# A change to a kernel

A Trainium2 kernel in Tile for eight cores. Each change is traced through the code before it is run; then its result is given, and at the end why.

## The inputs

From the reference program:

~~~python
D_MODEL = 1024
BATCH = 1
SEQ = 512
DEPTH = 2
HEAD_DIM = 64
N_HEADS_DSWA = 8
DSWA_GROUPS = ((128, 1), (512, 4), (2048, 16))
N_HEADS_DIFF = 4
DIFF_VDIM = 2 * HEAD_DIM
WIDTH_DSWA = N_HEADS_DSWA * HEAD_DIM
WIDTH_DIFF = N_HEADS_DIFF * DIFF_VDIM
MIX_WIDTH = WIDTH_DSWA + WIDTH_DIFF
IN_SPLITS = (WIDTH_DSWA,) * 4 + (WIDTH_DIFF,) * 4
IN_COLS = sum(IN_SPLITS)
ROPE_THETA = 500000.0
ROPE_DIM = HEAD_DIM // 4
PLE_DIM = 256
Q_BLOCK = 128
RMS_EPS = 1e-6
SUBLN_EPS = 1e-5
kernel_name = "hymba_dswa_diffattn_ple"
_drawn_inputs = setup_float32
def setup_float32(seed: int = 0) -> dict:
    key = jax.random.key(0)
    ks = jax.random.split(key, 16)
    f32 = jnp.float32
    nrm = lambda k, shape, scale: jax.random.normal(k, shape, f32) * scale
    return {
        "x": nrm(ks[0], (BATCH, SEQ, D_MODEL), 1.0),
        "p": nrm(ks[1], (DEPTH, BATCH, SEQ, PLE_DIM), 1.0),
        "attn_norm_gain": 1.0 + nrm(ks[2], (DEPTH, D_MODEL), 0.02),
        "w_in": nrm(ks[3], (DEPTH, D_MODEL, IN_COLS), D_MODEL ** -0.5),
        "w_out": nrm(ks[4], (DEPTH, MIX_WIDTH, D_MODEL), MIX_WIDTH ** -0.5),
        "lambda_q1": nrm(ks[5], (DEPTH, HEAD_DIM), 0.1),
        "lambda_k1": nrm(ks[6], (DEPTH, HEAD_DIM), 0.1),
        "lambda_q2": nrm(ks[7], (DEPTH, HEAD_DIM), 0.1),
        "lambda_k2": nrm(ks[8], (DEPTH, HEAD_DIM), 0.1),
        "subln_gain": 1.0 + nrm(ks[9], (DEPTH, DIFF_VDIM), 0.02),
        "ple_norm_gain": 1.0 + nrm(ks[10], (DEPTH, D_MODEL), 0.02),
        "w_ple_gate": nrm(ks[11], (DEPTH, D_MODEL, D_MODEL), D_MODEL ** -0.5),
        "w_ple": nrm(ks[12], (DEPTH, PLE_DIM, D_MODEL), 0.5 * PLE_DIM ** -0.5),
        "final_norm_gain": 1.0 + nrm(ks[13], (D_MODEL,), 0.02),
    }
def setup_float32(seed=0):
    import zlib
    import numpy as np
    out = dict(_drawn_inputs(seed))
    spreads = {}
    factors = {'attn_norm_gain': 3.275,
     'subln_gain': 6.817,
     'ple_norm_gain': 8.0,
     'final_norm_gain': 2.745}
    for name, (base, spread) in spreads.items():
        noise = np.random.default_rng([zlib.crc32(name.encode()), seed]).standard_normal(out[name].shape)
        drawn = base * np.exp(spread * noise) if base else spread * noise
        out[name] = __import__('jax').numpy.asarray(drawn.astype(out[name].dtype))
    for name, factor in factors.items():
        out[name] = (out[name] * factor).astype(out[name].dtype)
    return out
def setup_inputs():
    return {k: jnp.asarray(v).astype(jnp.bfloat16) for k, v in setup_float32(0).items()}
~~~

## The kernel

This version passes the check below.

~~~python
import math
import ml_dtypes
import numpy as np
import concourse.bass as bass
from concourse import mybir
BF = mybir.dt.bfloat16
HF = mybir.dt.float16
F32 = mybir.dt.float32
ACT = mybir.ActivationFunctionType
OP = mybir.AluOpType
AX = mybir.AxisListType
GROUPS = [list(range(8))]
S, D, L = 512, 1024, 2
NBF = ml_dtypes.bfloat16
def input_shard_spec():
    ax = ("core_a", "core_b", "hbm")
    return {"x": (None, ax, None), "p": (None, None, ax, None)}
def _log_scale():
    best = None
    for m in range(128, 256):
        a = np.float64(m) / 128.0
        b2, b3 = (np.float64(NBF(np.log(c) / a)) for c in (2.0, 3.0))
        err = max(abs(a * b2 - np.log(2.0)), abs(a * b3 - np.log(3.0)))
        if best is None or err < best[0]:
            best = (err, a, b2, b3)
    return best[1:]
def _constants():
    q = np.arange(128)[:, None]
    dist = 384 + q - np.arange(512)[None, :]
    count = (
        ((dist >= 0) & (dist <= 128)).astype(int)
        + ((dist >= 0) & (dist % 4 == 0))
        + ((dist >= 0) & (dist % 16 == 0))
    )
    alpha, b2, b3 = _log_scale()
    mask_a = np.select([count == 1, count == 2, count == 3], [0.0, b2, b3], -1e30)
    tri = np.where(np.arange(128)[None, :] <= q, 0.0, -1e30)
    eye = np.eye(128)
    rot = np.zeros((128, 128))
    inv = 500000.0 ** (-np.arange(8) * (2.0 / 16))
    ang = np.arange(S)[None, :] * inv[:, None]
    cos, sin = np.ones((128, S)), np.zeros((128, S))
    for b in (0, 64):
        for i in range(8):
            rot[b + i + 8, b + i] = -1.0
            rot[b + i, b + i + 8] = 1.0
        for o in (0, 8):
            cos[b + o : b + o + 8] = np.cos(ang)
            sin[b + o : b + o + 8] = np.sin(ang)
    cols = [eye * alpha, rot, tri, mask_a]
    return eye.astype(NBF), np.concatenate(cols, axis=1).astype(NBF), np.concatenate([cos, sin], axis=1).astype(np.float16)
def kernel(tc, ins, outs):
    nc = tc.nc
    out = outs[0]
    c_eye, c_bf, c_hf = _constants()
    eye_d = nc.inline_tensor(c_eye, name="eye_d")
    const_d = nc.inline_tensor(c_bf, name="consts")
    trig_d = nc.inline_tensor(c_hf, name="trig")
    par = np.zeros((8, 128, 2), np.float32)
    for c in range(8):
        par[c, :, c % 2] = 1.0
    par_d = nc.inline_tensor(par, name="parity")
    with (
        tc.sbuf_pool(name="w", bufs=1) as wp,
        tc.sbuf_pool(name="sb", bufs=1) as sb,
        tc.sbuf_pool(name="sm", bufs=4) as sm,
        tc.psum_pool(name="o", bufs=1) as po_,
        tc.psum_pool(name="s", bufs=4) as ps_,
        tc.psum_pool(name="t", bufs=2) as pt_,
        tc.manual_schedule(),
    ):
        pid = nc.partition_id()
        odd = pid % 2
        def ps(shape, dt=F32, name="s"):
            return ps_.tile(shape, dt, name=name, tag="s")
        def pt(shape, dt=F32, name="t"):
            return pt_.tile(shape, dt, name=name, tag="t")
        def warm(n):
            d = pt([128, 512])
            for _ in range(n):
                nc.tensor.matmul(d[:], lhsT=zero[:, 0:128], rhs=zero[:], start=True, stop=True)
        xo = wp.tile([64, D], BF, name="xo")
        nc.sync.dma_start(out=xo[:], in_=ins["x"][0])
        eye = wp.tile([128, 128], BF, name="eye")
        nc.scalar.dma_start(out=eye[:], in_=eye_d[:, :])
        nc.scalar.preload_act_table_set("natural_log_exp_and_others")
        gains_a = wp.tile([16, 128], BF, name="gains_a")
        nc.scalar.dma_start(out=gains_a[:], in_=ins["attn_norm_gain"].rearrange("l (k p) -> (l k) p", p=128))
        cst = wp.tile([128, 896], BF, name="cst")
        nc.scalar.dma_start(out=cst[:], in_=const_d[:, :])
        aeye, rot, tri = (cst[:, 128 * i : 128 * i + 128] for i in range(3))
        mask_a = cst[:, 384:896]
        eye = eye[:]
        wq = [wp.tile([128, 8, 4, 64], BF, name=f"wq{l}") for l in range(L)]
        wv = [wp.tile([128, 8, 192], BF, name=f"wv{l}") for l in range(L)]
        wg = [wp.tile([128, 8, 128], BF, name=f"wg{l}") for l in range(L)]
        wo = [wp.tile([128, 8, D], BF, name=f"wo{l}") for l in range(L)]
        wpg = [wp.tile([128, 8, D], BF, name=f"wpg{l}") for l in range(L)]
        wpl = [wp.tile([128, 2, D], BF, name=f"wpl{l}") for l in range(L)]
        w64 = [ins["w_in"][l].rearrange("(k p) (g c) -> p k g c", p=128, c=64) for l in range(L)]
        def gate(ap):
            nc.gpsimd.memset(ap, 0.0)
        def head_cols(l, g):
            return w64[l][:, :, bass.ds(g, 1), :].rearrange("p k g c -> p k (g c)")
        def load_q(l):
            for i, seg in enumerate((0, 4, 1, 5)):
                nc.sync.dma_start(out=wq[l][:, :, i, :], in_=head_cols(l, 8 * seg + pid))
        def load_vg(l):
            for i, g in enumerate((16 + pid, 49 + pid - odd, 48 + pid - odd)):
                nc.sync.dma_start(out=wv[l][:, :, 64 * i : 64 * i + 64], in_=head_cols(l, g))
            for i, g in enumerate((24 + pid + 32 * odd, 56 + pid - 32 * odd)):
                nc.sync.dma_start(out=wg[l][:, :, 64 * i : 64 * i + 64], in_=head_cols(l, g))
        def load_out(l):
            nc.sync.dma_start(out=wpl[l][:], in_=ins["w_ple"][l].rearrange("(k p) c -> p k c", p=128))
            src = ins["w_out"][l].rearrange("(k p) c -> p k c", p=128)
            for k in range(4):
                nc.sync.dma_start(out=wo[l][:, k, :], in_=src[:, k, :])
            for k in range(4, 8, 2):
                nc.sync.dma_start(out=wo[l][0:64, k : k + 2, :], in_=src[64:128, k : k + 2, :])
                nc.sync.dma_start(out=wo[l][64:128, k : k + 2, :], in_=src[0:64, k : k + 2, :])
            src = ins["w_ple_gate"][l].rearrange("(k p) c -> p k c", p=128)
            for k in range(8):
                nc.sync.dma_start(out=wpg[l][:, k, :], in_=src[:, k, :])
        load_q(0)
        trig = wp.tile([128, 1024], HF, name="trig")
        nc.sync.dma_start(out=trig[:], in_=trig_d[:, :])
        cos, sin = trig[:, 0:512], trig[:, 512:1024]
        gains_b = wp.tile([26, 128], BF, name="gains_b")
        parity = wp.tile([128, 2], F32, name="parity")
        po = wp.tile([64, L, 256], BF, name="po")
        lamv = wp.tile([128, 4, L, 64], BF, name="lamv")
        def load_small():
            nc.gpsimd.dma_start(out=gains_b[0:16, :], in_=ins["ple_norm_gain"].rearrange("l (k p) -> (l k) p", p=128))
            nc.gpsimd.dma_start(out=gains_b[16:24, :], in_=ins["final_norm_gain"].rearrange("(k p) -> k p", p=128))
            nc.gpsimd.dma_start(out=gains_b[24:26, 0:64], in_=ins["subln_gain"][:, 64:128])
            nc.gpsimd.dma_start(out=gains_b[24:26, 64:128], in_=ins["subln_gain"][:, 0:64])
            nc.gpsimd.dma_start(out=parity[:], in_=par_d[bass.ds(pid, 1)].rearrange("a p c -> (a p) c"))
            nc.gpsimd.dma_start(out=po[:], in_=ins["p"].rearrange("l b s d -> s (l b) d"))
            for i, n in enumerate(("lambda_q1", "lambda_k1", "lambda_q2", "lambda_k2")):
                nc.gpsimd.dma_start(out=lamv[:, i], in_=ins[n][:, :].unsqueeze(0).to_broadcast([128, L, 64]))
        ones_d = wp.tile([128, 128], BF, name="ones_d")
        nc.vector.memset(ones_d[:], 1.0 / D)
        ones_v = wp.tile([128, 128], BF, name="ones_v")
        nc.vector.memset(ones_v[:], 1.0 / 128)
        eps = wp.tile([128, 2], F32, name="eps")
        nc.vector.memset(eps[:, 0:1], 1e-6)
        nc.vector.memset(eps[:, 1:2], 1e-5)
        neg1 = wp.tile([128, 1], F32, name="neg1")
        nc.vector.memset(neg1[:], -1.0)
        zero = wp.tile([128, 512], BF, name="zero")
        nc.vector.memset(zero[:], 0.0)
        xt_ps = ps([128, 8, 64], BF)
        for k in range(8):
            nc.tensor.transpose(xt_ps[:, k, :], xo[:, 128 * k : 128 * k + 128], eye[0:64, 0:64])
        h = wp.tile([128, 8, 64], F32, name="h0")
        nc.vector.tensor_copy(out=h[:], in_=xt_ps[:])
        gt = wp.tile([128, 42], F32, name="gt")
        ga_ps = pt([128, 16], BF)
        nc.tensor.transpose(ga_ps[:], gains_a[:], eye[0:16, 0:16])
        nc.vector.tensor_copy(out=gt[:, 0:16], in_=ga_ps[:])
        hn_all = [wp.tile([128, 2, 8, 4, 64], HF, name=f"hn_all{l}") for l in range(L)]
        mix_in = [wp.tile([128, 8, 2, 64], HF, name=f"mix_in{l}") for l in range(L)]
        fin_all = wp.tile([64, 8, D], BF, name="fin_all")
        def bc4(ap):
            return ap.unsqueeze(1).to_broadcast([128, 4, 64])
        def col4(col):
            return gt[:, col : col + 4].unsqueeze(2).to_broadcast([128, 4, 64])
        def squares(sq, src, hh):
            nc.scalar.activation(sq[:, 4 * hh : 4 * hh + 4], src[:, 4 * hh : 4 * hh + 4], ACT.Square)
        def mean_sq(ms, sq, hh):
            for k in range(4 * hh, 4 * hh + 4):
                nc.tensor.matmul(ms[:], lhsT=ones_d[:], rhs=sq[:, k, :], start=k == 0, stop=k == 7)
        def rsqrt(ms):
            ln = sm.tile([128, 64], F32, name="ln", tag="ln")
            nc.scalar.activation(ln[:], ms[:], ACT.Ln, bias=eps[:, 0:1])
            r = sm.tile([128, 64], F32, name="r", tag="r")
            nc.scalar.activation(r[:], ln[:], ACT.Exp, scale=-0.5)
            return r
        def normed(src, col, dt=HF):
            sq = sb.tile([128, 8, 64], BF, name="sq", tag="sq")
            hg = sb.tile([128, 8, 64], F32, name="hg", tag="hg")
            hn = sb.tile([128, 8, 64], dt, name="hn", tag="hn")
            ms = pt([128, 64])
            for hh in range(2):
                squares(sq, src, hh)
                mean_sq(ms, sq, hh)
            for hh in range(2):
                ks = slice(4 * hh, 4 * hh + 4)
                nc.vector.tensor_tensor(out=hg[:, ks], in0=src[:, ks], in1=col4(col + 4 * hh), op=OP.mult)
            r = rsqrt(ms)
            for hh in range(2):
                ks = slice(4 * hh, 4 * hh + 4)
                nc.vector.tensor_tensor(out=hn[:, ks], in0=hg[:, ks], in1=bc4(r[:]), op=OP.mult)
                yield hn[:, ks]
        with tc.collective(
            replica_groups=GROUPS,
            shared_outs=[t[:] for t in (*hn_all, *mix_in, fin_all)],
            sems=8,
        ) as cc:
            for l in range(L):
                A = hn_all[l]
                for hh, part in enumerate(normed(h, 8 * l)):
                    cc.remote_dma_broadcast_einops(
                        A[:, hh].rearrange("p r k t -> p r (k t)"), part.rearrange("p k t -> p (k t)"),
                        remote_sem=cc.sems[3 * l + hh], repeat="R p f -> S p R f",
                    )
                warm(12)
                nc.scalar.preload_act_table_set("exp_and_others")
                if l == 0:
                    gate(wv[0][:, 0, 0:1])
                    load_small()
                    load_vg(0)
                else:
                    gate(wpl[l][:, 0, 0:1])
                load_out(l)
                h_hi = sb.tile([128, 8, 64], BF, name="h_hi", tag="h_hi")
                nc.vector.tensor_copy(out=h_hi[:], in_=h[:])
                h_lo = sb.tile([128, 8, 64], BF, name="h_lo", tag="h_lo")
                nc.vector.tensor_tensor(out=h_lo[:], in0=h[:], in1=h_hi[:], op=OP.subtract)
                at = sb.tile([128, 8, 8, 64], HF, name="at", tag="at")
                qk = [ps([128, 512]) for _ in range(2)]
                for hh in range(2):
                    cc.wait_inc(cc.sems[3 * l + hh], 16, acquire=[A[:, hh]])
                    nc.vector.tensor_copy(out=at[:, 4 * hh : 4 * hh + 4], in_=A[:, hh].rearrange("p r k t -> p k r t"))
                    for j in (1, 0):
                        for k in range(4):
                            kk = 4 * hh + k
                            nc.tensor.matmul(qk[j][:], lhsT=wq[l][:, kk, 2 * j : 2 * j + 2, :], rhs=A[:, hh, :, k, :], start=kk == 0, stop=kk == 7)
                vps = po_.tile([128, 4, 256], F32, name="vps", tag="o")
                gps = pt([128, 512])
                def v_proj(bs):
                    for b in bs:
                        for k in range(8):
                            nc.tensor.matmul(vps[:, b, 0:192], lhsT=at[:, k, 2 * b : 2 * b + 2, :], rhs=wv[l][:, k, :], start=k == 0, stop=k == 7)
                def g_proj(ks):
                    for k in ks:
                        nc.tensor.matmul(gps[:], lhsT=wg[l][:, k, :], rhs=A[:, k // 4, :, k % 4, :], start=k == 0, stop=k == 7)
                qt, kt = (sb.tile([128, 512], HF, name="roped", tag=f"roped{j}") for j in range(2))
                raw_k = sb.tile([128, 512], HF, name="raw_k", tag="raw_k")
                raw_q = sb.tile([128, 512], HF, name="raw_q", tag="raw_q")
                nc.scalar.copy(raw_k[:], qk[1][:])
                for c0 in (256, 0):
                    nc.scalar.mul(raw_q[:, c0 : c0 + 256], qk[0][:, c0 : c0 + 256], 0.125)
                rps_k, rps_q = ps([128, 512]), ps([128, 512])
                def rope(raw, rps, dst, cs):
                    u = sb.tile([128, 512], HF, name="ropeu", tag="ropeu", bufs=2)
                    nc.vector.tensor_tensor(out=u[:, cs], in0=raw[:, cs], in1=cos[:, cs], op=OP.mult)
                    t = sb.tile([128, 512], HF, name="ropet", tag="ropet", bufs=2)
                    nc.vector.tensor_tensor(out=t[:, cs], in0=rps[:, cs], in1=sin[:, cs], op=OP.mult)
                    nc.vector.tensor_tensor(out=dst[:, cs], in0=u[:, cs], in1=t[:, cs], op=OP.add)
                nc.tensor.matmul(rps_k[:], lhsT=rot, rhs=raw_k[:], start=True, stop=True)
                g_proj(range(4))
                for c0 in (256, 0):
                    nc.tensor.matmul(rps_q[:, c0 : c0 + 256], lhsT=rot, rhs=raw_q[:, c0 : c0 + 256], start=True, stop=True)
                g_proj(range(4, 8))
                v_proj((0,))
                rope(raw_k, rps_k, kt, slice(0, 512))
                rope(raw_q, rps_q, qt, slice(256, 512))
                rope(raw_q, rps_q, qt, slice(0, 256))
                th = sb.tile([128, 512], F32, name="th", tag="th")
                nc.scalar.activation(th[:], gps[:], ACT.Tanh, scale=0.5)
                seq = [(i, u_) for i in (3, 2, 1, 0) for u_ in (1, 0)]
                sps, nms, prs, dens, tpss, ptrs = {}, {}, {}, {}, {}, {}
                def scores(j):
                    i, u_ = seq[j]
                    n = 128 * (i + 1)
                    rows = slice(64 * u_, 64 * u_ + 64)
                    s_ = sps[j] = ps([128, 512])
                    nc.tensor.matmul(s_[:, 0:n], lhsT=qt[rows, 128 * i : n], rhs=kt[rows, 0:n], start=True, stop=u_ == 1)
                    if u_ == 0:
                        nc.tensor.matmul(s_[:, 0:n], lhsT=aeye, rhs=mask_a[:, 512 - n : 512], start=False, stop=True)
                    else:
                        nc.tensor.matmul(s_[:, n - 128 : n], lhsT=eye, rhs=tri, start=False, stop=True, skip_group_check=True)
                def softmax(j):
                    i, u_ = seq[j]
                    n = 128 * (i + 1)
                    nm = sm.tile([128, 1], F32, name="nm", tag="nm")
                    nc.vector.tensor_reduce(out=nm[:], in_=sps[j][:, 0:n], axis=AX.X, op=OP.max, negate=True)
                    pr = prs[j] = sb.tile([128, 512], HF, name="pr", tag="pr", bufs=4)
                    den = dens[j] = sm.tile([128, 1], F32, name="den", tag="den")
                    nc.scalar.activation(pr[:, 0:n], sps[j][:, 0:n], ACT.Exp, bias=nm[:], accum_out=den[:])
                def transposed(j):
                    i, u_ = seq[j]
                    dg = sm.tile([128, 128], HF, name="dg", tag="dg")
                    rd = sm.tile([128, 1], F32, name="rd", tag="rd")
                    nc.gpsimd.tensor_tensor(out=rd[:], in0=dens[j][:], in1=neg1[:], op=OP.pow)
                    nc.gpsimd.tensor_scalar_mul(dg[:], eye, rd[:])
                    tp = tpss[j] = pt([128, 4, 128])
                    for b in range(i + 1):
                        nc.tensor.matmul(tp[:, b, :], lhsT=prs[j][:, 128 * b : 128 * b + 128], rhs=dg[:], start=True, stop=True)
                def evac(j):
                    i, u_ = seq[j]
                    pr_t = ptrs[j] = sb.tile([128, 4, 128], HF, name="ptr", tag="ptr", bufs=4)
                    if j in (1, 2, 5, 7):
                        nc.scalar.copy(pr_t[:, 0 : i + 1], tpss[j][:, 0 : i + 1])
                    else:
                        nc.vector.tensor_copy(out=pr_t[:, 0 : i + 1], in_=tpss[j][:, 0 : i + 1])
                send = sb.tile([128, 8, 2, 64], HF, name="send", tag="send")
                def values(j):
                    i, u_ = seq[j]
                    v_ = vd if u_ else va
                    for b in range(i + 1):
                        nc.tensor.matmul(ops_[:, u_, 128 * i : 128 * i + 128], lhsT=v_[:, b, :], rhs=ptrs[j][:, b, :], start=b == 0, stop=b == i)
                    if i % 2 == 0:
                        o_v = ops_[:, u_, 128 * i : 128 * i + 256].rearrange("p (r t) -> p r t", r=4)
                        gr = slice(2 * i, 2 * i + 4)
                        if u_ == 0:
                            nc.vector.scalar_tensor_tensor(out=send[:, gr, 1, :], in0=o_v, scalar=0.5, in1=sg[:].rearrange("p (r t) -> p r t", r=8)[:, gr], op0=OP.mult, op1=OP.mult)
                        else:
                            nc.scalar.copy(send[:, gr, 0, :], o_v)
                for j in range(4):
                    scores(j)
                v_proj((1, 2, 3))
                softmax(0)
                softmax(1)
                va = sb.tile([128, 4, 128], HF, name="va", tag="va")
                vd = sb.tile([128, 4, 128], HF, name="vd", tag="vd")
                nc.scalar.copy(vd[:], vps[:, :, 64:192])
                softmax(2)
                for j in range(2):
                    nc.vector.tensor_scalar(out=va[:, :, 64 * j : 64 * j + 64], in0=vps[:, :, 0:64], scalar1=parity[:, j : j + 1], scalar2=parity[:, 1 - j : 2 - j], op0=OP.mult, op1=OP.add)
                sg = sb.tile([128, 512], F32, name="sg", tag="sg")
                ops_ = po_.tile([128, 2, 512], F32, name="ops", tag="o")
                for j in range(8):
                    transposed(j)
                    if j + 4 < 8:
                        scores(j + 4)
                    if j + 3 < 8:
                        softmax(j + 3)
                    if j == 0:
                        nc.vector.scalar_tensor_tensor(out=sg[:], in0=th[:], scalar=1.0, in1=gps[:], op0=OP.add, op1=OP.mult)
                    evac(j)
                    if j:
                        values(j - 1)
                values(7)
                M = mix_in[l]
                cc.remote_dma_broadcast_einops(
                    M[:].rearrange("p r a t -> p r (a t)"), send[:].rearrange("p r a t -> p r (a t)"),
                    remote_sem=cc.sems[3 * l + 2], rearrange="R p S f -> S p R f",
                )
                nc.scalar.preload_act_table_set("natural_log_exp_and_others")
                if l + 1 < L:
                    gate(wq[l + 1][:, 0, 0, 0:1])
                    load_q(l + 1)
                    load_vg(l + 1)
                if l == 0:
                    gb_ps = pt([128, 26], BF)
                    nc.tensor.transpose(gb_ps[:], gains_b[:], eye[0:26, 0:26])
                    nc.vector.tensor_copy(out=gt[:, 16:42], in_=gb_ps[:])
                    prod = wp.tile([128, 2, L, 64], F32, name="prod")
                    nc.vector.tensor_tensor(out=prod[:], in0=lamv[:, 0::2], in1=lamv[:, 1::2], op=OP.mult)
                    lsum = wp.tile([128, 2, L], F32, name="lsum")
                    nc.vector.tensor_reduce(out=lsum[:], in_=prod[:], axis=AX.X, op=OP.add)
                    lexp = wp.tile([128, 2, L], F32, name="lexp")
                    nc.scalar.activation(lexp[:], lsum[:], ACT.Exp)
                    nlam = wp.tile([128, L], F32, name="nlam")
                    nc.vector.tensor_tensor(out=nlam[:], in0=lexp[:, 1], in1=lexp[:, 0], op=OP.subtract)
                    sgain = wp.tile([128, L], F32, name="sgain")
                    for i in range(L):
                        li = 0.8 - 0.6 * math.exp(-0.3 * i)
                        nc.vector.tensor_scalar_add(nlam[:, i : i + 1], nlam[:, i : i + 1], -li)
                        nc.vector.tensor_scalar_mul(sgain[:, i : i + 1], gt[:, 40 + i : 41 + i], 1.0 - li)
                    pt_ps = ps([128, L, 2, 64], BF)
                    for i in range(L):
                        for k in range(2):
                            nc.tensor.transpose(pt_ps[:, i, k, :], po[:, i, 128 * k : 128 * k + 128], eye[0:64, 0:64])
                    ptok = wp.tile([128, L, 2, 64], BF, name="ptok")
                    nc.vector.tensor_copy(out=ptok[:], in_=pt_ps[:])
                e_ps = ps([128, 8, 64])
                for m in range(8):
                    for k in range(2):
                        nc.tensor.matmul(e_ps[:, m, :], lhsT=wpl[l][:, k, 128 * m : 128 * m + 128], rhs=ptok[:, l, k, :], start=k == 0, stop=k == 1)
                e = sb.tile([128, 8, 64], F32, name="e", tag="e")
                nc.vector.tensor_scalar_mul(e[:], e_ps[:], 0.5)
                warm(6)
                cc.wait_inc(cc.sems[3 * l + 2], 16, acquire=[M[:]])
                od = sb.tile([128, 4, 64], F32, name="od", tag="od")
                nc.vector.scalar_tensor_tensor(out=od[:], in0=M[:, 1::2, 0, :], scalar=nlam[:, l : l + 1], in1=M[:, 0::2, 0, :], op0=OP.mult, op1=OP.add)
                mix = sb.tile([128, 8, 64], HF, name="mix", tag="mix")
                nc.gpsimd.tensor_copy(out=mix[0:64, 0:4, :], in_=M[0:64, 0::2, 1, :])
                nc.vector.tensor_copy(out=mix[64:128, 0:4, :], in_=M[64:128, 1::2, 1, :])
                osq = sb.tile([128, 4, 64], BF, name="osq", tag="osq")
                nc.scalar.activation(osq[:], od[:], ACT.Square)
                yps = ps([128, 8, 64])
                for i, part in enumerate((h_hi, h_lo)):
                    nc.tensor.matmul(yps[:].rearrange("p k t -> p (k t)"), lhsT=eye, rhs=part[:].rearrange("p k t -> p (k t)"), start=i == 0, stop=i == 1)
                def out_proj(ks, ms_):
                    for m in ms_:
                        for k in ks:
                            nc.tensor.matmul(yps[:, m, :], lhsT=wo[l][:, k, 128 * m : 128 * m + 128], rhs=mix[:, k, :], start=False, stop=k % 4 == 3, skip_group_check=True)
                vs = pt([128, 256])
                nc.tensor.matmul(vs[:], lhsT=ones_v[:], rhs=osq[:].rearrange("p h t -> p (h t)"), start=True, stop=True)
                out_proj(range(4), range(8))
                lnv = sb.tile([128, 256], F32, name="lnv", tag="lnv")
                nc.scalar.activation(lnv[:], vs[:], ACT.Ln, bias=eps[:, 1:2])
                rv = sb.tile([128, 4, 64], F32, name="rv", tag="rv")
                nc.scalar.activation(rv[:].rearrange("p h t -> p (h t)"), lnv[:], ACT.Exp, scale=-0.5)
                gg = sb.tile([128, 4, 64], F32, name="gg", tag="gg")
                nc.vector.scalar_tensor_tensor(out=gg[0:64], in0=od[0:64], scalar=sgain[0:64, l : l + 1], in1=M[0:64, 1::2, 1, :], op0=OP.mult, op1=OP.mult)
                nc.vector.scalar_tensor_tensor(out=gg[64:128], in0=od[64:128], scalar=sgain[64:128, l : l + 1], in1=M[64:128, 0::2, 1, :], op0=OP.mult, op1=OP.mult)
                nc.vector.tensor_tensor(out=mix[:, 4:8, :], in0=gg[:], in1=rv[:], op=OP.mult)
                out_proj(range(4, 8), range(8))
                h1 = sb.tile([128, 8, 64], F32, name="h1", tag="h1")
                hg = sb.tile([128, 8, 64], BF, name="hgb", tag="hgb")
                sq = sb.tile([128, 8, 64], BF, name="sq", tag="sq")
                ms = pt([128, 64])
                zps = ps([128, 8, 64])
                nc.tensor.matmul(zps[:].rearrange("p k t -> p (k t)"), lhsT=eye, rhs=zero[:], start=True, stop=True)
                def gate_proj(hh, ms_):
                    for m in ms_:
                        for k in range(4 * hh, 4 * hh + 4):
                            nc.tensor.matmul(zps[:, m, :], lhsT=wpg[l][:, k, 128 * m : 128 * m + 128], rhs=hg[:, k, :], start=False, stop=k % 4 == 3, skip_group_check=True)
                for hh in range(2):
                    ks = slice(4 * hh, 4 * hh + 4)
                    nc.vector.tensor_tensor(out=hg[:, ks], in0=yps[:, ks], in1=col4(16 + 8 * l + 4 * hh), op=OP.mult)
                    squares(sq, yps, hh)
                gate_proj(0, range(4))
                mean_sq(ms, sq, 0)
                gate_proj(0, range(4, 8))
                mean_sq(ms, sq, 1)
                gate_proj(1, range(8))
                r = rsqrt(ms)
                nc.scalar.preload_act_table_set("exp_and_others")
                nc.vector.tensor_copy(out=h1[:], in_=yps[:])
                warm(10)
                h2 = sb.tile([128, 8, 64], F32, name="h2", tag="h2", bufs=2)
                z = sb.tile([128, 8, 64], F32, name="z", tag="z")
                tz = sb.tile([128, 8, 64], F32, name="tz", tag="tz")
                f = sb.tile([128, 8, 64], F32, name="f", tag="f")
                for hh in range(2):
                    ks = slice(4 * hh, 4 * hh + 4)
                    nc.vector.tensor_tensor(out=z[:, ks], in0=zps[:, ks], in1=bc4(r[:]), op=OP.mult)
                    nc.scalar.activation(tz[:, ks], z[:, ks], ACT.Tanh, scale=0.5)
                nc.scalar.preload_act_table_set("natural_log_exp_and_others")
                for hh in range(2):
                    ks = slice(4 * hh, 4 * hh + 4)
                    nc.vector.scalar_tensor_tensor(out=f[:, ks], in0=tz[:, ks], scalar=1.0, in1=e[:, ks], op0=OP.add, op1=OP.mult)
                    nc.vector.tensor_tensor(out=h2[:, ks], in0=h1[:, ks], in1=f[:, ks], op=OP.add)
                h = h2
            fo = wp.tile([64, D], BF, name="fo")
            for hh, part in enumerate(normed(h, 32, BF)):
                fps = ps([64, 512], BF)
                for k in range(4):
                    nc.tensor.transpose(fps[:, 128 * k : 128 * k + 128], part[:, k, :], eye)
                cols = slice(512 * hh, 512 * hh + 512)
                (nc.scalar.copy if hh else nc.vector.tensor_copy)(fo[:, cols], fps[:])
                cc.remote_dma_broadcast_einops(fin_all[:, :, cols], fo[:, cols], remote_sem=cc.sems[6 + hh], repeat="R p f -> S p R f")
            for hh in range(2):
                cols = slice(512 * hh, 512 * hh + 512)
                cc.wait_inc(cc.sems[6 + hh], 16, acquire=[fin_all[:, :, cols]])
                (nc.scalar if hh else nc.sync).dma_start(out=out[0].rearrange("(r p) d -> p r d", p=64)[:, :, cols], in_=fin_all[:, :, cols])
~~~

## The check

Each version is built for the chip and then run in the instruction-level simulator with its race detector on. The run must end, and the outputs must be finite and agree with the reference within bounds. A version can fail by a data race, a semaphore race, a deadlock, NaN or inf, wrong values, a read of memory that it has not written, or a refusal by the build. The simulator fills memory that was never written with NaN and refuses most reads of bytes that still belong to an earlier tile. Tile gives a tile its slot at its first write; tiles of one tag take their slots in the order in which the code first writes them, while other ready work may be reordered; a deadlock over slots is found when the kernel is built.

## Change 1, to the kernel above

~~~diff
--- before.py
+++ after.py
@@ -158,7 +158,7 @@
         ga_ps = pt([128, 16], BF)
         nc.tensor.transpose(ga_ps[:], gains_a[:], eye[0:16, 0:16])
         nc.vector.tensor_copy(out=gt[:, 0:16], in_=ga_ps[:])
-        hn_all = [wp.tile([128, 2, 8, 4, 64], HF, name=f"hn_all{l}") for l in range(L)]
+        hn_all = [wp.tile([128, 4, 8, 2, 64], HF, name=f"hn_all{l}") for l in range(L)]
         mix_in = [wp.tile([128, 8, 2, 64], HF, name=f"mix_in{l}") for l in range(L)]
         fin_all = wp.tile([64, 8, D], BF, name="fin_all")
         def bc4(ap):
@@ -176,7 +176,7 @@
             r = sm.tile([128, 64], F32, name="r", tag="r")
             nc.scalar.activation(r[:], ln[:], ACT.Exp, scale=-0.5)
             return r
-        def normed(src, col, dt=HF):
+        def normed(src, col, dt=HF, parts=4):
             sq = sb.tile([128, 8, 64], BF, name="sq", tag="sq")
             hg = sb.tile([128, 8, 64], F32, name="hg", tag="hg")
             hn = sb.tile([128, 8, 64], dt, name="hn", tag="hn")
@@ -188,23 +188,24 @@
                 ks = slice(4 * hh, 4 * hh + 4)
                 nc.vector.tensor_tensor(out=hg[:, ks], in0=src[:, ks], in1=col4(col + 4 * hh), op=OP.mult)
             r = rsqrt(ms)
-            for hh in range(2):
-                ks = slice(4 * hh, 4 * hh + 4)
-                nc.vector.tensor_tensor(out=hn[:, ks], in0=hg[:, ks], in1=bc4(r[:]), op=OP.mult)
+            n = 8 // parts
+            for i in range(parts):
+                ks = slice(n * i, n * i + n)
+                nc.vector.tensor_tensor(out=hn[:, ks], in0=hg[:, ks], in1=r[:].unsqueeze(1).to_broadcast([128, n, 64]), op=OP.mult)
                 yield hn[:, ks]
         with tc.collective(
             replica_groups=GROUPS,
             shared_outs=[t[:] for t in (*hn_all, *mix_in, fin_all)],
-            sems=8,
+            sems=12,
         ) as cc:
             for l in range(L):
                 A = hn_all[l]
                 for hh, part in enumerate(normed(h, 8 * l)):
                     cc.remote_dma_broadcast_einops(
                         A[:, hh].rearrange("p r k t -> p r (k t)"), part.rearrange("p k t -> p (k t)"),
-                        remote_sem=cc.sems[3 * l + hh], repeat="R p f -> S p R f",
+                        remote_sem=cc.sems[5 * l + hh], repeat="R p f -> S p R f",
                     )
-                warm(12)
+                warm(8)
                 nc.scalar.preload_act_table_set("exp_and_others")
                 if l == 0:
                     gate(wv[0][:, 0, 0:1])
@@ -218,59 +219,45 @@
                 h_lo = sb.tile([128, 8, 64], BF, name="h_lo", tag="h_lo")
                 nc.vector.tensor_tensor(out=h_lo[:], in0=h[:], in1=h_hi[:], op=OP.subtract)
                 at = sb.tile([128, 8, 8, 64], HF, name="at", tag="at")
-                qk = [ps([128, 512]) for _ in range(2)]
-                for hh in range(2):
-                    cc.wait_inc(cc.sems[3 * l + hh], 16, acquire=[A[:, hh]])
-                    nc.vector.tensor_copy(out=at[:, 4 * hh : 4 * hh + 4], in_=A[:, hh].rearrange("p r k t -> p k r t"))
-                    for j in (1, 0):
-                        for k in range(4):
-                            kk = 4 * hh + k
-                            nc.tensor.matmul(qk[j][:], lhsT=wq[l][:, kk, 2 * j : 2 * j + 2, :], rhs=A[:, hh, :, k, :], start=kk == 0, stop=kk == 7)
+                qp, kp = ps([128, 512]), ps([128, 512])
+                for i in range(4):
+                    cc.wait_inc(cc.sems[5 * l + i], 16, acquire=[A[:, i]])
+                    nc.vector.tensor_copy(out=at[:, 2 * i : 2 * i + 2], in_=A[:, i].rearrange("p r k t -> p k r t"))
+                    for j, o_ in ((1, kp), (0, qp)):
+                        for k in range(2 * i, 2 * i + 2):
+                            nc.tensor.matmul(o_[:], lhsT=wq[l][:, k, 2 * j : 2 * j + 2, :], rhs=A[:, i, :, k % 2, :], start=k == 0, stop=k == 7)
                 vps = po_.tile([128, 4, 256], F32, name="vps", tag="o")
                 gps = pt([128, 512])
-                def v_proj(bs):
-                    for b in bs:
-                        for k in range(8):
-                            nc.tensor.matmul(vps[:, b, 0:192], lhsT=at[:, k, 2 * b : 2 * b + 2, :], rhs=wv[l][:, k, :], start=k == 0, stop=k == 7)
+                def v_proj(b):
+                    for k in range(8):
+                        nc.tensor.matmul(vps[:, b, 0:192], lhsT=at[:, k, 2 * b : 2 * b + 2, :], rhs=wv[l][:, k, :], start=k == 0, stop=k == 7)
                 def g_proj(ks):
                     for k in ks:
-                        nc.tensor.matmul(gps[:], lhsT=wg[l][:, k, :], rhs=A[:, k // 4, :, k % 4, :], start=k == 0, stop=k == 7)
+                        nc.tensor.matmul(gps[:], lhsT=wg[l][:, k, :], rhs=A[:, k // 2, :, k % 2, :], start=k == 0, stop=k == 7)
                 qt, kt = (sb.tile([128, 512], HF, name="roped", tag=f"roped{j}") for j in range(2))
                 raw_k = sb.tile([128, 512], HF, name="raw_k", tag="raw_k")
                 raw_q = sb.tile([128, 512], HF, name="raw_q", tag="raw_q")
-                nc.scalar.copy(raw_k[:], qk[1][:])
-                for c0 in (256, 0):
-                    nc.scalar.mul(raw_q[:, c0 : c0 + 256], qk[0][:, c0 : c0 + 256], 0.125)
                 rps_k, rps_q = ps([128, 512]), ps([128, 512])
+                lo, hi = slice(0, 256), slice(256, 512)
+                def rotated(rps, raw, cs):
+                    nc.tensor.matmul(rps[:, cs], lhsT=rot, rhs=raw[:, cs], start=True, stop=True)
                 def rope(raw, rps, dst, cs):
                     u = sb.tile([128, 512], HF, name="ropeu", tag="ropeu", bufs=2)
                     nc.vector.tensor_tensor(out=u[:, cs], in0=raw[:, cs], in1=cos[:, cs], op=OP.mult)
                     t = sb.tile([128, 512], HF, name="ropet", tag="ropet", bufs=2)
                     nc.vector.tensor_tensor(out=t[:, cs], in0=rps[:, cs], in1=sin[:, cs], op=OP.mult)
                     nc.vector.tensor_tensor(out=dst[:, cs], in0=u[:, cs], in1=t[:, cs], op=OP.add)
-                nc.tensor.matmul(rps_k[:], lhsT=rot, rhs=raw_k[:], start=True, stop=True)
-                g_proj(range(4))
-                for c0 in (256, 0):
-                    nc.tensor.matmul(rps_q[:, c0 : c0 + 256], lhsT=rot, rhs=raw_q[:, c0 : c0 + 256], start=True, stop=True)
-                g_proj(range(4, 8))
-                v_proj((0,))
-                rope(raw_k, rps_k, kt, slice(0, 512))
-                rope(raw_q, rps_q, qt, slice(256, 512))
-                rope(raw_q, rps_q, qt, slice(0, 256))
-                th = sb.tile([128, 512], F32, name="th", tag="th")
-                nc.scalar.activation(th[:], gps[:], ACT.Tanh, scale=0.5)
-                seq = [(i, u_) for i in (3, 2, 1, 0) for u_ in (1, 0)]
-                sps, nms, prs, dens, tpss, ptrs = {}, {}, {}, {}, {}, {}
+                seq = [(i, u_) for i in (1, 3, 2, 0) for u_ in (1, 0)]
+                sps, prs, dens, tpss, ptrs = {}, {}, {}, {}, {}
                 def scores(j):
-                    i, u_ = seq[j]
+                    i = seq[j][0]
                     n = 128 * (i + 1)
-                    rows = slice(64 * u_, 64 * u_ + 64)
-                    s_ = sps[j] = ps([128, 512])
-                    nc.tensor.matmul(s_[:, 0:n], lhsT=qt[rows, 128 * i : n], rhs=kt[rows, 0:n], start=True, stop=u_ == 1)
-                    if u_ == 0:
-                        nc.tensor.matmul(s_[:, 0:n], lhsT=aeye, rhs=mask_a[:, 512 - n : 512], start=False, stop=True)
-                    else:
-                        nc.tensor.matmul(s_[:, n - 128 : n], lhsT=eye, rhs=tri, start=False, stop=True, skip_group_check=True)
+                    sps[j], sps[j + 1] = ps([128, 512]), ps([128, 512])
+                    for u_ in (1, 0):
+                        rows = slice(64 * u_, 64 * u_ + 64)
+                        nc.tensor.matmul(sps[j + 1 - u_][:, 0:n], lhsT=qt[rows, 128 * i : n], rhs=kt[rows, 0:n], start=True, stop=u_ == 1)
+                    nc.tensor.matmul(sps[j][:, n - 128 : n], lhsT=eye, rhs=tri, start=False, stop=True, skip_group_check=True)
+                    nc.tensor.matmul(sps[j + 1][:, 0:n], lhsT=aeye, rhs=mask_a[:, 512 - n : 512], start=False, stop=True)
                 def softmax(j):
                     i, u_ = seq[j]
                     n = 128 * (i + 1)
@@ -281,20 +268,20 @@
                     nc.scalar.activation(pr[:, 0:n], sps[j][:, 0:n], ACT.Exp, bias=nm[:], accum_out=den[:])
                 def transposed(j):
                     i, u_ = seq[j]
+                    rd = sm.tile([128, 1], F32, name="rd", tag="rd")
+                    nc.vector.reciprocal(rd[:], dens[j][:])
                     dg = sm.tile([128, 128], HF, name="dg", tag="dg")
-                    rd = sm.tile([128, 1], F32, name="rd", tag="rd")
-                    nc.gpsimd.tensor_tensor(out=rd[:], in0=dens[j][:], in1=neg1[:], op=OP.pow)
-                    nc.gpsimd.tensor_scalar_mul(dg[:], eye, rd[:])
+                    nc.vector.tensor_scalar_mul(dg[:], eye, rd[:])
                     tp = tpss[j] = pt([128, 4, 128])
                     for b in range(i + 1):
                         nc.tensor.matmul(tp[:, b, :], lhsT=prs[j][:, 128 * b : 128 * b + 128], rhs=dg[:], start=True, stop=True)
                 def evac(j):
                     i, u_ = seq[j]
                     pr_t = ptrs[j] = sb.tile([128, 4, 128], HF, name="ptr", tag="ptr", bufs=4)
-                    if j in (1, 2, 5, 7):
+                    if j in (2, 4, 6):
+                        nc.vector.tensor_copy(out=pr_t[:, 0 : i + 1], in_=tpss[j][:, 0 : i + 1])
+                    else:
                         nc.scalar.copy(pr_t[:, 0 : i + 1], tpss[j][:, 0 : i + 1])
-                    else:
-                        nc.vector.tensor_copy(out=pr_t[:, 0 : i + 1], in_=tpss[j][:, 0 : i + 1])
                 send = sb.tile([128, 8, 2, 64], HF, name="send", tag="send")
                 def values(j):
                     i, u_ = seq[j]
@@ -308,35 +295,63 @@
                             nc.vector.scalar_tensor_tensor(out=send[:, gr, 1, :], in0=o_v, scalar=0.5, in1=sg[:].rearrange("p (r t) -> p r t", r=8)[:, gr], op0=OP.mult, op1=OP.mult)
                         else:
                             nc.scalar.copy(send[:, gr, 0, :], o_v)
-                for j in range(4):
-                    scores(j)
-                v_proj((1, 2, 3))
+                for cs in (lo, hi):
+                    nc.scalar.copy(raw_k[:, cs], kp[:, cs])
+                    nc.scalar.mul(raw_q[:, cs], qp[:, cs], 0.125)
+                rotated(rps_k, raw_k, lo)
+                rotated(rps_q, raw_q, lo)
+                g_proj(range(2))
+                rotated(rps_k, raw_k, hi)
+                rotated(rps_q, raw_q, hi)
+                g_proj(range(2, 5))
+                rope(raw_k, rps_k, kt, lo)
+                rope(raw_q, rps_q, qt, lo)
+                scores(0)
+                g_proj(range(5, 8))
+                rope(raw_k, rps_k, kt, hi)
                 softmax(0)
                 softmax(1)
+                rope(raw_q, rps_q, qt, hi)
+                scores(2)
+                th = sb.tile([128, 512], F32, name="th", tag="th")
+                nc.scalar.activation(th[:], gps[:], ACT.Tanh, scale=0.5)
+                gc = sb.tile([128, 512], F32, name="gc", tag="gc")
+                nc.scalar.copy(gc[:], gps[:])
+                sg = sb.tile([128, 512], F32, name="sg", tag="sg")
+                nc.gpsimd.scalar_tensor_tensor(out=sg[:], in0=th[:], scalar=1.0, in1=gc[:], op0=OP.add, op1=OP.mult)
+                softmax(2)
+                v_proj(0)
+                v_proj(1)
+                transposed(0)
+                v_proj(2)
+                softmax(3)
+                evac(0)
+                transposed(1)
+                scores(4)
+                v_proj(3)
+                evac(1)
                 va = sb.tile([128, 4, 128], HF, name="va", tag="va")
                 vd = sb.tile([128, 4, 128], HF, name="vd", tag="vd")
                 nc.scalar.copy(vd[:], vps[:, :, 64:192])
-                softmax(2)
-                for j in range(2):
-                    nc.vector.tensor_scalar(out=va[:, :, 64 * j : 64 * j + 64], in0=vps[:, :, 0:64], scalar1=parity[:, j : j + 1], scalar2=parity[:, 1 - j : 2 - j], op0=OP.mult, op1=OP.add)
-                sg = sb.tile([128, 512], F32, name="sg", tag="sg")
+                softmax(4)
+                nc.scalar.activation(va[:, :, 0:64], vps[:, :, 0:64], ACT.Identity, scale=parity[:, 0:1], bias=parity[:, 1:2])
+                nc.vector.tensor_scalar(out=va[:, :, 64:128], in0=vps[:, :, 0:64], scalar1=parity[:, 1:2], scalar2=parity[:, 0:1], op0=OP.mult, op1=OP.add)
                 ops_ = po_.tile([128, 2, 512], F32, name="ops", tag="o")
-                for j in range(8):
+                for j in range(2, 8):
                     transposed(j)
-                    if j + 4 < 8:
-                        scores(j + 4)
+                    if j == 3:
+                        scores(6)
                     if j + 3 < 8:
                         softmax(j + 3)
-                    if j == 0:
-                        nc.vector.scalar_tensor_tensor(out=sg[:], in0=th[:], scalar=1.0, in1=gps[:], op0=OP.add, op1=OP.mult)
                     evac(j)
-                    if j:
-                        values(j - 1)
+                    if j == 2:
+                        values(0)
+                    values(j - 1)
                 values(7)
                 M = mix_in[l]
                 cc.remote_dma_broadcast_einops(
                     M[:].rearrange("p r a t -> p r (a t)"), send[:].rearrange("p r a t -> p r (a t)"),
-                    remote_sem=cc.sems[3 * l + 2], rearrange="R p S f -> S p R f",
+                    remote_sem=cc.sems[5 * l + 4], rearrange="R p S f -> S p R f",
                 )
                 nc.scalar.preload_act_table_set("natural_log_exp_and_others")
                 if l + 1 < L:
@@ -366,14 +381,17 @@
                             nc.tensor.transpose(pt_ps[:, i, k, :], po[:, i, 128 * k : 128 * k + 128], eye[0:64, 0:64])
                     ptok = wp.tile([128, L, 2, 64], BF, name="ptok")
                     nc.vector.tensor_copy(out=ptok[:], in_=pt_ps[:])
+                yps = [ps([128, 4, 64]) for _ in range(2)]
+                for hh in range(2):
+                    for i, part in enumerate((h_hi, h_lo)):
+                        nc.tensor.matmul(yps[hh][:].rearrange("p k t -> p (k t)"), lhsT=eye, rhs=part[:, 4 * hh : 4 * hh + 4].rearrange("p k t -> p (k t)"), start=i == 0, stop=i == 1)
                 e_ps = ps([128, 8, 64])
                 for m in range(8):
                     for k in range(2):
                         nc.tensor.matmul(e_ps[:, m, :], lhsT=wpl[l][:, k, 128 * m : 128 * m + 128], rhs=ptok[:, l, k, :], start=k == 0, stop=k == 1)
                 e = sb.tile([128, 8, 64], F32, name="e", tag="e")
                 nc.vector.tensor_scalar_mul(e[:], e_ps[:], 0.5)
-                warm(6)
-                cc.wait_inc(cc.sems[3 * l + 2], 16, acquire=[M[:]])
+                cc.wait_inc(cc.sems[5 * l + 4], 16, acquire=[M[:]])
                 od = sb.tile([128, 4, 64], F32, name="od", tag="od")
                 nc.vector.scalar_tensor_tensor(out=od[:], in0=M[:, 1::2, 0, :], scalar=nlam[:, l : l + 1], in1=M[:, 0::2, 0, :], op0=OP.mult, op1=OP.add)
                 mix = sb.tile([128, 8, 64], HF, name="mix", tag="mix")
@@ -381,13 +399,10 @@
                 nc.vector.tensor_copy(out=mix[64:128, 0:4, :], in_=M[64:128, 1::2, 1, :])
                 osq = sb.tile([128, 4, 64], BF, name="osq", tag="osq")
                 nc.scalar.activation(osq[:], od[:], ACT.Square)
-                yps = ps([128, 8, 64])
-                for i, part in enumerate((h_hi, h_lo)):
-                    nc.tensor.matmul(yps[:].rearrange("p k t -> p (k t)"), lhsT=eye, rhs=part[:].rearrange("p k t -> p (k t)"), start=i == 0, stop=i == 1)
                 def out_proj(ks, ms_):
                     for m in ms_:
                         for k in ks:
-                            nc.tensor.matmul(yps[:, m, :], lhsT=wo[l][:, k, 128 * m : 128 * m + 128], rhs=mix[:, k, :], start=False, stop=k % 4 == 3, skip_group_check=True)
+                            nc.tensor.matmul(yps[m // 4][:, m % 4, :], lhsT=wo[l][:, k, 128 * m : 128 * m + 128], rhs=mix[:, k, :], start=False, stop=k % 4 == 3, skip_group_check=True)
                 vs = pt([128, 256])
                 nc.tensor.matmul(vs[:], lhsT=ones_v[:], rhs=osq[:].rearrange("p h t -> p (h t)"), start=True, stop=True)
                 out_proj(range(4), range(8))
@@ -404,16 +419,17 @@
                 hg = sb.tile([128, 8, 64], BF, name="hgb", tag="hgb")
                 sq = sb.tile([128, 8, 64], BF, name="sq", tag="sq")
                 ms = pt([128, 64])
-                zps = ps([128, 8, 64])
-                nc.tensor.matmul(zps[:].rearrange("p k t -> p (k t)"), lhsT=eye, rhs=zero[:], start=True, stop=True)
+                zps = [ps([128, 4, 64]) for _ in range(2)]
+                for hh in range(2):
+                    nc.tensor.matmul(zps[hh][:].rearrange("p k t -> p (k t)"), lhsT=eye, rhs=zero[:, 0:256], start=True, stop=True)
                 def gate_proj(hh, ms_):
                     for m in ms_:
                         for k in range(4 * hh, 4 * hh + 4):
-                            nc.tensor.matmul(zps[:, m, :], lhsT=wpg[l][:, k, 128 * m : 128 * m + 128], rhs=hg[:, k, :], start=False, stop=k % 4 == 3, skip_group_check=True)
+                            nc.tensor.matmul(zps[m // 4][:, m % 4, :], lhsT=wpg[l][:, k, 128 * m : 128 * m + 128], rhs=hg[:, k, :], start=False, stop=k % 4 == 3, skip_group_check=True)
                 for hh in range(2):
                     ks = slice(4 * hh, 4 * hh + 4)
-                    nc.vector.tensor_tensor(out=hg[:, ks], in0=yps[:, ks], in1=col4(16 + 8 * l + 4 * hh), op=OP.mult)
-                    squares(sq, yps, hh)
+                    nc.vector.tensor_tensor(out=hg[:, ks], in0=yps[hh][:], in1=col4(16 + 8 * l + 4 * hh), op=OP.mult)
+                    nc.scalar.activation(sq[:, ks], yps[hh][:], ACT.Square)
                 gate_proj(0, range(4))
                 mean_sq(ms, sq, 0)
                 gate_proj(0, range(4, 8))
@@ -421,15 +437,16 @@
                 gate_proj(1, range(8))
                 r = rsqrt(ms)
                 nc.scalar.preload_act_table_set("exp_and_others")
-                nc.vector.tensor_copy(out=h1[:], in_=yps[:])
-                warm(10)
+                for hh in range(2):
+                    nc.vector.tensor_copy(out=h1[:, 4 * hh : 4 * hh + 4], in_=yps[hh][:])
+                warm(7)
                 h2 = sb.tile([128, 8, 64], F32, name="h2", tag="h2", bufs=2)
                 z = sb.tile([128, 8, 64], F32, name="z", tag="z")
                 tz = sb.tile([128, 8, 64], F32, name="tz", tag="tz")
                 f = sb.tile([128, 8, 64], F32, name="f", tag="f")
                 for hh in range(2):
                     ks = slice(4 * hh, 4 * hh + 4)
-                    nc.vector.tensor_tensor(out=z[:, ks], in0=zps[:, ks], in1=bc4(r[:]), op=OP.mult)
+                    nc.vector.tensor_tensor(out=z[:, ks], in0=zps[hh][:], in1=bc4(r[:]), op=OP.mult)
                     nc.scalar.activation(tz[:, ks], z[:, ks], ACT.Tanh, scale=0.5)
                 nc.scalar.preload_act_table_set("natural_log_exp_and_others")
                 for hh in range(2):
@@ -438,14 +455,14 @@
                     nc.vector.tensor_tensor(out=h2[:, ks], in0=h1[:, ks], in1=f[:, ks], op=OP.add)
                 h = h2
             fo = wp.tile([64, D], BF, name="fo")
-            for hh, part in enumerate(normed(h, 32, BF)):
+            for hh, part in enumerate(normed(h, 32, BF, 2)):
                 fps = ps([64, 512], BF)
                 for k in range(4):
                     nc.tensor.transpose(fps[:, 128 * k : 128 * k + 128], part[:, k, :], eye)
                 cols = slice(512 * hh, 512 * hh + 512)
                 (nc.scalar.copy if hh else nc.vector.tensor_copy)(fo[:, cols], fps[:])
-                cc.remote_dma_broadcast_einops(fin_all[:, :, cols], fo[:, cols], remote_sem=cc.sems[6 + hh], repeat="R p f -> S p R f")
+                cc.remote_dma_broadcast_einops(fin_all[:, :, cols], fo[:, cols], remote_sem=cc.sems[10 + hh], repeat="R p f -> S p R f")
             for hh in range(2):
                 cols = slice(512 * hh, 512 * hh + 512)
-                cc.wait_inc(cc.sems[6 + hh], 16, acquire=[fin_all[:, :, cols]])
+                cc.wait_inc(cc.sems[10 + hh], 16, acquire=[fin_all[:, :, cols]])
                 (nc.scalar if hh else nc.sync).dma_start(out=out[0].rearrange("(r p) d -> p r d", p=64)[:, :, cols], in_=fin_all[:, :, cols])
~~~

### Trace

1. The diff in order:
- `hn_all` becomes `[128, 4, 8, 2, 64]`. `normed` yields 4 parts; `sems=12`; indices become `5 * l + hh`, `5 * l + 4`, `10 + hh`.
- `warm` counts change, and `warm(6)` goes.
- `qk` becomes `qp`, `kp` (tag s), filled over four waits.
- Rope is split into `lo`/`hi`. `seq` starts with i = 1, and `scores` writes two s tiles.
- The reciprocal and `dg` move to VectorE, and `evac` swaps engines.
- `gc` is new, `sg` moves to GpSimd, and half of `va` moves to ScalarE.
- `yps`, `zps` become two tiles each; `yps` moves before `e_ps`.
- The final norm uses 2 parts.

2. Semaphores. Layer 0 sends on 0,1,2,3 and 4; layer 1 on 5,6,7,8 and 9; the end on 10 and 11. That is twelve distinct indices with `sems=12`, and each is waited on once, for 16. Could a wait be met by another send's increment? No index repeats, so no.

3. Broadcast shapes. With `parts=4`, n = 2 and the slices are 0:2, 2:4, 4:6, 6:8. A part flattened is [128, 128], and `A[:, hh]` flattened is [128, 8, 128]. Chunk k is stored at `A[:, k // 2, :, k % 2]`, the form that `g_proj` and the q/k loop use: k = 5 gives A[:, 2, :, 1]. `at[:, 2 * i : 2 * i + 2]` fills all eight k. The final call passes 2, so `part[:, k, :]` with k < 4 stays in range. Every read is written under its own index.

4. Tag s (4 banks), early part. First writes run kp, qp, rps_k, rps_q. `scores(0)` needs two slots again; kp and qp are free after the four `raw` copies. `scores(2)` needs the rps slots, and the last reader, `rope(raw_q, rps_q, qt, hi)`, is issued before it. `scores(4)` needs tiles 0 and 1, read by softmax 0 and 1; `scores(6)` at j = 3 needs 2 and 3, read by softmax 2 and 3. Each release is issued earlier and depends on no later PE work.

5. Does `scores(0)` read an unwritten part of qt or kt? For i = 1, n = 256: qt[128:256] and kt[0:256], both written by the two `lo` ropes. `scores(2)` has i = 3 and reads to 512, after both `hi` ropes. The tile index `j + 1 - u_` gives u_ = 1 to j and u_ = 0 to j + 1, matching `seq`. The two row halves write different banks, which meets the row-tile rule. The mask matmuls add on bits set by the `start=True` over 0:n.

6. rps banks. `rotated` runs `start=True` on `lo`, then on `hi`. The second clears bits, not data, as the Trainium skill's PSUM page states, and nothing accumulates there afterwards. Both PE writes precede the rope reads in the code, so Tile orders the bank.

7. Tag t (2 banks). Order: ms, warm, gps, tp0, tp1. tp0 takes the bank of the finished warm tile. tp1 needs gps, whose readers `th` and `gc` are issued before `transposed(0)`. tp2 waits on `evac(0)` and tp3 on `evac(1)`, both earlier. The split `g_proj` calls keep one accumulation open in gps, and no other matmul touches that bank.

8. Tag o. vps is 4 KiB, two banks; blocks 0,1 then 2,3. `v_proj` calls finish one block before the next start. `ops_` is first written by `values(0)` at j = 2, after the reads by `vd` and both `va` halves. ScalarE needs no later PE result to reach them: its `softmax(4)` waits on `scores(4)`, issued before `v_proj(3)`. No cycle.

9. Does the new order send half-written output? The sends fire at even i and read columns 128i to 128i + 256. i = 2 comes after i = 3, and i = 0 after i = 1. Row groups 4:8 and 0:4 fill `send`. `start=True` in a bank clears only bits of finished columns.

10. Rotating buffers. pr4 needs pr0, read by `transposed(0)`; pr5 at j = 2 needs pr1. ptr4 at j = 4 needs ptr0, read by `values(0)` at j = 2. den and nm have four slots; den is read by `transposed`, nm already by the exp in `softmax`.

11. Operands. `gc` copies gps to SBUF, so the GpSimd `scalar_tensor_tensor` reads only SBUF (th, gc), as the PSUM rule requires. `Identity` takes parity[:, 0:1] as scale and parity[:, 1:2] as bias: v * p0 + p1, equal to the replaced j = 0 form. The skill allows [128,1] pointers for both. `nc.vector.reciprocal` replaces a power of -1.

12. Tag s, late part: yps[0], yps[1], e_ps, zps[0], zps[1]. Could zps[1] wait for ever? yps stays live until the h1 copies, which come after `r`, after `gate_proj`, after zps[1] on PE. Under strict rotation zps[1] would land on yps[0]: a cycle. But slots come from a free pool at first write. When zps is written, only the two yps tiles need to be live: e_ps ends with `e`, and the fourth slot's earlier user is finished. Two free banks serve two zps tiles, so this closes under free-pool allocation only.

13. Accumulation there. Each yps tile gets h_hi with `start=True` over all 256 columns, then h_lo, then `out_proj` with `start=False`: m = 5 goes to yps[1], column block 1. zps is zeroed the same way, setting the bits. h_hi and h_lo exist well before the moved matmuls.

14. Space, since `gc` adds 2048 bytes. Weights 92160; other w tiles about 53216; sb 61952 including gc; sm 3072 plus about 384 for small tiles. The total is about 210784 of about 208 KiB. It fits, by about 2 KiB.

15. VectorE's reciprocal, `dg` and reductions form an in-order queue: `softmax(3)` waits on `scores(2)`, already issued, and `transposed(1)` waits on exp 1. Nothing points forward.

16. Weighed: no certain fault. The riskiest new access is the first write of zps[1] while both yps tiles live, closed by the `nc.vector.tensor_scalar_mul(e[:], e_ps[:], 0.5)` line, which frees a bank for the pool. The narrow space margin and the GpSimd form come next. The forecast is that the version passes.

Verdict before the run: it passes the check (chance of passing: 77 in 100).

### Result

The version was refused by the build.

~~~text
ValueError: I-360: Engine Pool is invalid for TensorScalarPtr instruction. Must be DVE. A scalar_tensor_tensor runs only on the Vector engine (DVE), and the compiler refuses the program. Use nc.vector.scalar_tensor_tensor
~~~

## Trying a fix

The message says that a `scalar_tensor_tensor` was given to the Pool engine and that only the Vector engine (DVE) accepts it. The only such call is `nc.gpsimd.scalar_tensor_tensor(out=sg[:], in0=th[:], scalar=1.0, in1=gc[:], op0=OP.add, op1=OP.mult)`, a line of the change. Step 11 checked that both tensors lie in SBUF, which holds, but not that the engine has the fused instruction. The other calls of this kind, in `values`, `od`, `gg` and `f`, are all on `nc.vector`. The repair has to supply (th + 1) * gc in instructions that Pool accepts, since moving this work off VectorE is the change's aim and `gc` exists only for it. The base kernel already runs `nc.gpsimd.tensor_tensor` on fp32. So th * gc is written to `sg`, then gc is added: th * gc + gc is the same value.

~~~diff
--- before.py
+++ after.py
@@ -319,5 +319,6 @@
                 nc.scalar.copy(gc[:], gps[:])
                 sg = sb.tile([128, 512], F32, name="sg", tag="sg")
-                nc.gpsimd.scalar_tensor_tensor(out=sg[:], in0=th[:], scalar=1.0, in1=gc[:], op0=OP.add, op1=OP.mult)
+                nc.gpsimd.tensor_tensor(out=sg[:], in0=th[:], in1=gc[:], op=OP.mult)
+                nc.gpsimd.tensor_tensor(out=sg[:], in0=sg[:], in1=gc[:], op=OP.add)
                 softmax(2)
                 v_proj(0)
~~~

Both new lines read and write SBUF only, in fp32, through an instruction that the base kernel already issues on Pool. The second reads what the first wrote, and Tile orders the pair. No tile is added, so the count stays near 210784 of about 208 KiB. What remains is what the refusal may have hidden: that narrow margin, and `zps[1]` finding a free bank of tag s while both `yps` tiles live. Both counts close, so a pass is likely. Chance of passing: 84 in 100.

The patched version passed the check.

The run confirms the cause: with those two `nc.gpsimd.tensor_tensor` lines the version builds and passes; it was not run on a chip. The patch cures the fault for the check. The sum stays on GpSimd and no part of the change is given up; the cost is a second Pool instruction. The cause's "is the same value" holds only up to rounding: the fused form rounds th + 1 and then the product, the patch rounds th * gc and then the sum.

## Why change 1 failed

The engine rule comes from the message; the Trainium skill (GPSIMD page) gives GpSimd `tensor_tensor`, `memset` and `tensor_copy`. Before the change the line for `sg` was issued through `nc.vector`, and that choice protected it. Scalar-pointer work as such is not banned on GpSimd: the passing kernel before the change issues `nc.gpsimd.tensor_scalar_mul(dg[:], eye, rd[:])`.

On a chip. The build refuses this version, so no program exists and nothing reaches a chip.

The trace in hindsight. Step 11 went wrong. It named the right operation and closed the point with "the GpSimd `scalar_tensor_tensor` reads only SBUF (th, gc), as the PSUM rule requires". That assumes that the operation exists on the engine, which nothing supported. A search of the code before the change would have raised the doubt: `nc.gpsimd` issues only `memset`, `dma_start`, `tensor_copy`, `tensor_tensor` and `tensor_scalar_mul` there. Step 16 listed "the GpSimd form" as a lesser risk, but gave no reason and still forecast a pass.

Step 14's sum is about right: padding the small tiles to 32 bytes gives 210720 rather than 210784, still inside the limit of about 208 KiB. Step 12 ends rightly with no deadlock, and the patched version has the same tiles, but its cycle is not one. The `h1` copies come after `r` in the code, yet they run on VectorE, read only `yps`, and have nothing ahead of them in that queue that waits for `zps` or `gate_proj`. Even if `zps[1]` had to take the bank of `yps[0]`, that bank would become free, so "under free-pool allocation only" is false and the pass does not test that reading.

To carry over. When a change moves an operation to another engine, check that the engine accepts that operation itself as well as the memory of its operands; a `scalar_tensor_tensor` must stay on VectorE.
